# A change to a kernel

A Trainium2 kernel in raw Bass. Each change is traced through the code before it is run; then its result is given, and at the end why.

## The inputs

From the reference program:

~~~python
D_MODEL = 1024
BATCH = 1
SEQ = 256
DEPTH = 2
D_FF = 2816
D_POOL = 256
POOL_WINDOWS = (2, 4, 8, 16)
POOL_GROUP = D_POOL // len(POOL_WINDOWS)
D_CONV = 256
CONV_WIDTH = 3
NA_HEADS = 8
NA_HEAD_DIM = 64
D_NA = NA_HEADS * NA_HEAD_DIM
D_MIX = D_POOL + D_CONV + D_NA
GRID_W = 64
NA_ROWS = 8
NA_COLS = 16
D_IN = D_POOL + 3 * D_CONV + 3 * D_NA
ALPHA = (2.0 * DEPTH) ** 0.25
BETA = (8.0 * DEPTH) ** -0.25
LN_EPS = 1e-5
NEG_INF = -1e30
N_MEM = 256
N_BRANCH = 3
NORM_EPS = 1e-6
MLA_HEADS = 8
MLA_NOPE = 64
MLA_ROPE = 32
MLA_V = 64
MLA_Q_RANK = 256
MLA_KV_RANK = 128
ROPE_THETA = 10000.0
Q_BLOCK = 128
MLA_W = MLA_HEADS * MLA_V
GLA_HEADS = 4
GLA_DK = 64
GLA_DV = 128
GLA_GATE_RANK = 16
GLA_GATE_NORM = 16.0
GLA_CHUNK = 64
GLA_W = GLA_HEADS * GLA_DV
RWKV_HEADS = 8
RWKV_N = 64
RWKV_DECAY_RANK = 64
RWKV_ICLR_RANK = 64
RWKV_GATE_RANK = 160
RWKV_GN_EPS = 64e-5
RWKV_W = RWKV_HEADS * RWKV_N
RWKV_COLS = 3 * RWKV_W + RWKV_DECAY_RANK + RWKV_ICLR_RANK + RWKV_GATE_RANK
def setup_inputs(seed=0):
    out = dict(first_inputs(seed))
    for name, value in second_inputs(seed + 1).items():
        if name != "x":
            out[name + "_2"] = value
    return out
def setup_inputs(seed=0):
    import zlib
    import numpy as np
    out = dict(_drawn_inputs(seed))
    spreads = {}
    factors = {'rpb': 8.0,
     'mla_q_norm_2': 5.692,
     'mla_kv_norm_2': 3.02,
     'rwkv_ln_b_2': 14.844,
     'gla_norm_2': 3.162,
     'rwkv_w_decay_2': 4.166,
     'rwkv_a0_2': 3.785,
     'rwkv_k_k_2': 3.687,
     'rwkv_k_a_2': 3.153,
     'rwkv_ln_w_2': 3.571}
    for name, (base, spread) in spreads.items():
        noise = np.random.default_rng([zlib.crc32(name.encode()), seed]).standard_normal(out[name].shape)
        drawn = base * np.exp(spread * noise) if base else spread * noise
        out[name] = __import__('jax').numpy.asarray(drawn.astype(out[name].dtype))
    for name, factor in factors.items():
        out[name] = (out[name] * factor).astype(out[name].dtype)
    return out
~~~

## The kernel

This version passes the check below. Parts that the changes do not touch are left out, as marked.

~~~python
from contextlib import ExitStack
import concourse.bass as bass
import numpy as np
from concourse import mybir
F32 = mybir.dt.float32
F32R = mybir.dt.float32r
I32 = mybir.dt.int32
ACT = mybir.ActivationFunctionType
ALU = mybir.AluOpType
AX = mybir.AxisListType
P = 128
D = 1024
S = 256
LAYERS = 2
KD = D // P
F = 2816
TILES = F // P
ALPHA = (2.0 * LAYERS) ** 0.25
# ... lines 19 to 21 left out
RAW, SPLIT = 6, 3
# ... lines 23 to 36 left out
CHUNK = 64
# ... lines 38 to 44 stand in the diff
TURN1 = 6.28125
# ... lines 46 to 53 left out
def const_layout():
    at, n = {}, 0
# ... lines 56 to 59 left out
        at[name] = n
# ... lines 61 to 98 left out
def build(nc, a, out, stop=None):
    ctx = ExitStack()
    with ctx:
# ... lines 102 to 104 left out
        def sem(name):
            if name not in sems:
                sems[name] = ctx.enter_context(nc.semaphore(name))
            return sems[name]
        WHOLE = ("arrived", "all_arrived", "cleared", "loaded", "stored", "positions_here", "pool_w_cleared", "rope_set", "angle_ready",
                 "rope_sin", "rope_step", "ones_set")
        arrived, all_arrived, cleared, loaded, stored, positions_here, sem_pw, rope_set, _, _, _, ones_set = [sem(n) for n in WHOLE]
        ps = ctx.enter_context(nc.psum_tensor("ps", [P, 8, 512], F32))
# ... lines 113 to 119 left out
        zT = sb("zT", [P, KD, S])
        yT = sb("yT", [P, KD, S])
# ... lines 122 to 124 left out
        work = sb("work", [P, 16 * S])
# ... lines 126 to 135 left out
        def view(lo, *shape, of=None):
            n = int(np.prod(shape))
            v = (arena if of is None else of)[:, lo:lo + n]
            names = "abcd"[:len(shape)]
            return v if len(shape) == 1 else v.rearrange(
                f"p ({' '.join(names)}) -> p {' '.join(names)}", **dict(zip(names[1:], shape[1:])))
# ... lines 142 to 160 left out
        pool_w = view(13444, 2, P)
# ... lines 162 to 167 stand in the diff
        w_alpha = view(12288, S)
# ... lines 169 to 195 left out
        rw_a = view(15744, 4, S)
# ... lines 197 to 203 stand in the diff
        rw_pow = yT[:, 0:4, :].rearrange("p a (k t) -> p a k t", k=4)
        rw_t = yT[:, 4:6, :].rearrange("p a (k t) -> p a k t", k=4)
        rw_x = yT[:, 6, :].rearrange("p (k t) -> p k t", k=4)
        rw_u = yT[:, 7, :].rearrange("p (k t) -> p k t", k=4)
# ... lines 208 to 210 left out
        mem_k = view(2048, KD, S)
# ... lines 212 to 217 stand in the diff
        E_FILL = E_IN + 2 * FIRST_SLOTS
        C1_FFN1, C1_IN, C1_OUT, C1_FFN2 = range(0, 16, 4)
        C_FFN1, C_IN, C_AB, C_RW, C_OUT, C_KV, C_Q, C_O, C_FFN2 = 0, 4, 8, 12, 14, 18, 22, 26, 30
# ... lines 221 to 224 left out
        def sp_load(sp, e, src, it=0):
            if e >= RAW:
                sp.wait_ge(sem("split_low"), e - RAW + 1 + it * RAW)
# ... lines 228 to 248 left out
        def three(o, left, right, first, last, **kw):
            (lh, ll), (rh, rl) = left, right
            nc.tensor.matmul(o, lh, rh, start=first, stop=False, **kw)
            nc.tensor.matmul(o, lh, rl, start=False, stop=False, **kw)
            return nc.tensor.matmul(o, ll, rh, start=False, stop=last, **kw)
        def piece(e, k=KD):
            return [w[:, e % SPLIT, :].rearrange("p (k c) -> p k c", k=k) for w in (w_hi, w_lo)]
        def at2(pair, *index):
            return [v[index] for v in pair]
        ALL = slice(None)
        given = (in_hi, in_lo)
        def pe_ffn(pe, n, e0, chunk):
# ... lines 261 to 263 left out
                    pe.wait_ge(sem("split_low"), e + 1 + it * RAW)
# ... lines 265 to 267 left out
                            pe.wait_ge(sem("in_ready"), chunk + k // 2 + 1)
                        mm = three(ps[:, 4 + j % 2, i * S:(i + 1) * S], at2(w, ALL, k, ALL), at2(given, ALL, k, ALL),
                                   k == 0, k == KD - 1)
                    mm.then_inc(sem("piece_used"), 1)
            def down(j, it=0, last=False):
                e = e0 + (FFN_PIECES - 1 if last else 3 * j + 4)
                pe.wait_ge(sem("split_low"), e + 1 + it * RAW)
                pe.wait_ge(sem("hidden_ready"), n * TILES + j + 1 + it * 2)
                w = piece(e, 1)
# ... lines 277 to 283 stand in the diff
            with pe.Fori(0, TILES // 2 - 1) as it:
                for j in (2, 3):
# ... lines 286 to 291 stand in the diff
                q = q0 + i
                if q >= 4:
                    pe.wait_ge(sem("linear_taken"), q - 3)
                for products in group(4 + q % 4, e):
                    pe.wait_ge(sem("split_low"), e + 1)
                    seen = 0
                    for k, o, left, right, first, last in products:
                        if e == e0 and k // 2 == seen:
                            seen += 1
                            pe.wait_ge(sem("in_ready"), chunk + seen)
                        mm = three(o, left, right, first, last, skip_group_check=True)
                    mm.then_inc(sem("piece_used"), 1)
                    e += 1
# ... lines 305 to 307 left out
        def tokens(bank, e):
# ... lines 309 to 330 stand in the diff
                    pe.wait_ge(sem(tag), chunk + k // 2 + 1)
                mm = nc.tensor.matmul(ps[:, bank, 0:S], ones[:, 0:P], src[:, k, :], start=(k == 0), stop=(k == KD - 1))
# ... lines 333 to 336 left out
        def two_tiles(bank):
            return ps[:, bank, :].rearrange("p (c t) -> p c t", c=2)
        def pe_attention(pe, tag, heads, scores, values, fill=lambda n: None):
            for i in range(heads + 3):
# ... lines 341 to 361 left out
                if 0 <= h < heads:
# ... lines 363 to 365 left out
                    for o, v in values(h):
                        for kt in range(HALF):
                            mm = nc.tensor.matmul(o, v(kt), att_pT[:, h % 2, kt, :], start=(kt == 0),
                                                  stop=(kt == HALF - 1))
                    mm.then_inc(sem(tag + "_values"), 1)
        def act_split(act, e, it=0):
            act.wait_ge(HERE[e % RAW], 16 * (e // RAW + 1) + it * 16)
            if e >= SPLIT:
                act.wait_ge(sem("piece_used"), e - SPLIT + 1 + it * RAW)
            nc.scalar.activation(w_hi[:, e % SPLIT, :], raw[:, e % RAW, :], ACT.Copy).then_inc(sem("split_high"), 1)
        def act_in_split(act, n, src, ready, tile=0):
            for c in range(src.shape[1] // 2):
                ready(c)
                nc.scalar.activation(in_hi[:, tile + 2 * c:tile + 2 * c + 2, :], src[:, 2 * c:2 * c + 2, :], ACT.Copy)\
                    .then_inc(sem("in_high"), 1)
# ... lines 381 to 383 left out
                    act.wait_ge(sem("piece_used"), e0 + e + 1 + it * RAW)
# ... lines 385 to 405 left out
        def act_linear(act, q0, e0, dests, square=False):
            for i, dst in enumerate(dests):
                e = e0 + 2 * i
                act_split(act, e + SPLIT)
                act.wait_ge(sem("piece_used"), e + 2)
# ... lines 411 to 413 left out
                nc.scalar.activation(dst, src, ACT.Copy).then_inc(sem("linear_taken"), 1)
# ... lines 415 to 432 stand in the diff
                if q < FILL_GLA + 4:
                    c = (q - FILL_GLA - 2) * S
                    return gla_v[:, :, c:c + S], ACT.Copy
                for first, end, dst, f in ((FILL_GLA + 4, FILL_RWKV, gla_g, ACT.Copy),
                                           (FILL_RWKV, FILL_GATES, rz[:, :, 1:], ACT.Copy),
                                           (FILL_GATES, MIX_SLOTS, gates, ACT.Sigmoid)):
                    if first <= q < end:
                        return dst[:, 2 * (q - first):2 * (q - first) + 2, :], f
# ... lines 441 to 450 left out
        def act_attention(act, tag, heads, outs, take=lambda n: None):
# ... lines 452 to 474 left out
            def link(self, ins):
                self.n += 1
                ins.then_inc(self.sem, 1)
                self.eng.wait_ge(self.sem, self.n)
        def low_part(eng, e, it=0):
            eng.wait_ge(sem("split_high"), e + 1 + it * RAW)
            eng.tensor_tensor(w_lo[:, e % SPLIT, :], raw[:, e % RAW, :],
                                                 w_hi[:, e % SPLIT, :].bitcast(F32), ALU.subtract)\
                .then_inc(sem("split_low"), 1)
        def pool_low(pool, e0, n):
            if e0:
                pool.wait_ge(sem("split_low"), e0)
# ... lines 487 to 494 left out
            pool.wait_ge(sem("split_high"), E_FILL)
            for e in range(E_FILL, E_BRANCH + SPLIT):
                pool.wait_ge(HERE[e % RAW], 16 * (e // RAW + 1))
                pool.wait_ge(sem("piece_used"), e - SPLIT + 1)
                pool.tensor_tensor(w_hi[:, e % SPLIT, :], raw[:, e % RAW, :], one, ALU.mult).then_inc(sem("split_high"), 1)
                low_part(pool, e)
        def dve_in_split(dve, n, src, produce=None, tile=0):
            chunks = src.shape[1] // 2
            if produce is not None:
                produce(0)
            for c in range(chunks):
                if produce is not None and c + 1 < chunks:
                    produce(c + 1)
                dve.wait_ge(sem("in_high"), n + c + 1)
                lo, hi = tile + 2 * c, tile + 2 * c + 2
                nc.vector.tensor_tensor(in_lo[:, lo:hi, :], src[:, 2 * c:2 * c + 2, :], in_hi[:, lo:hi, :].bitcast(F32),
                                        ALU.subtract).then_inc(sem("in_ready"), 1)
# ... lines 512 to 525 left out
            dve.wait_ge(sem("split_low"), e0 + SPLIT)
# ... lines 527 to 532 left out
        def dve_ln(dve, steps, n, bank, alpha, y, ready, chunk=None):
            pairs = [slice(2 * c, 2 * c + 2) for c in range(KD // 2)]
            for c, two in enumerate(pairs):
                ready(c)
                nc.vector.scalar_tensor_tensor(zT[:, two, :], xT[:, two, :], alpha, y(c), ALU.mult, ALU.add)\
                    .then_inc(sem("ln_in"), 1)
            dve.wait_ge(sem("stat_sum"), 2 * n + 1)
            dve.wait_ge(sem("ln_in"), 4 * n + 4)
            for two in pairs:
                nc.vector.scalar_tensor_tensor(zT[:, two, :], over_two(ps[:, bank, 0:S]), -1.0 / D, zT[:, two, :], ALU.mult,
                                               ALU.add)\
                    .then_inc(sem("ln_centred"), 1)
            dve_inverse(dve, steps, n)
            dve.wait_ge(sem("ln_centred"), 4 * n + 4)
            g, b = V1["ln_g"] + n * KD, V1["ln_b"] + n * KD
            def produce(c):
                steps.link(nc.vector.tensor_tensor(zT[:, pairs[c], :], zT[:, pairs[c], :], over_two(rstd[:, :]), ALU.mult))
                for k in (2 * c, 2 * c + 1):
                    ins = nc.vector.tensor_scalar(xT[:, k, :], zT[:, k, :], vec1[:, g + k:g + k + 1],
                                                  vec1[:, b + k:b + k + 1], ALU.mult, ALU.add)
                ins.then_inc(sem("x_ready"), 1)
            if chunk is not None:
                dve_in_split(dve, chunk, xT, produce)
            else:
                for c in range(KD // 2):
                    produce(c)
# ... lines 559 to 589 left out
        def act_rms(act, n, src, ready):
            for c in range(KD // 2):
                ready(c)
                nc.scalar.activation(sq[:, 2 * c:2 * c + 2, :], src(c), ACT.Square).then_inc(sem("rms_square"), 1)
        def act_rms_std(act, n):
            act_std(act, n, n, RMS_BANK[n], "eps_rms")
        def dve_rms(dve, steps, n, src, gain, dst, chunk, tag="in_raw"):
# ... lines 597 to 629 left out
            pe.wait_ge(sem("linear_taken"), FIRST_SLOTS)
# ... lines 631 to 655 left out
            act.wait_ge(sem("linear_taken"), 2)
# ... lines 657 to 685 left out
            dve.wait_ge(sem("linear_taken"), 3)
# ... lines 687 to 696 left out
        GLA_AT = [CHUNK * i * (i + 1) // 2 for i in range(CHUNKS)]
# ... lines 698 to 712 left out
            pe.wait_ge(sem("mla_out"), MLA_HEADS)
            pe.wait_ge(sem("filling_taken"), FILL_GLA + 4 - FIRST_SLOTS)
# ... lines 715 to 751 left out
            act.wait_ge(sem("filling_taken"), FILL_RWKV - FIRST_SLOTS)
# ... lines 753 to 759 left out
        def dve_gla(dve, steps):
# ... lines 761 to 775 left out
            dve.wait_ge(sem("filling_taken"), FILL_GLA + 2 - FIRST_SLOTS)
            for i in range(CHUNKS):
                n, at = CHUNK * (i + 1), GLA_AT[i]
# ... lines 779 to 781 left out
            for h in range(GLA_HEADS):
                dve.wait_ge(sem("gla_scores"), h + 1)
# ... lines 784 to 789 stand in the diff
                ins = nc.vector.scalar_tensor_tensor(o_gla[:, 2 * b:2 * b + 2, :],
# ... lines 791 to 794 left out
            nc.vector.tensor_tensor(o_gla, o_gla, gla_g[:, :, :], ALU.mult).then_inc(sem("gla_done"), 1)
        POWERS = 5
        W = CHUNK
        HEADS = [(t, slice(64 * half, 64 * half + 64)) for t in range(4) for half in range(2)]
# ... lines 799 to 803 left out
        def four(bank):
            return ps[:, bank, 0:4 * W].rearrange("p (t c) -> p t c", t=4)
        def pe_rwkv(pe, fill):
# ... lines 807 to 816 left out
            fill(1)
# ... lines 818 to 838 stand in the diff
                                         keys[o, t, at], rw_pr[o, t, :, at], start=True, stop=True)
                    mm = nc.tensor.matmul(ps[o, 7, t * W:(t + 1) * W], rw_pr[o, t, 0, at], rw_bh[o, t, at], start=True,
# ... lines 841 to 844 left out
                def power(i, t, o):
# ... lines 846 to 851 stand in the diff
                        pe.wait_ge(sem("rw_pow_b"), (POWERS - 1) * n + i - 1)
                    for t, o in HEADS:
                        a, b = power(i - 1, t, o)
                        mm = nc.tensor.matmul(ps[o, 0, t * W:(t + 1) * W], b, a, start=True, stop=True)
# ... lines 856 to 863 stand in the diff
                    for t, o in HEADS:
# ... lines 865 to 889 stand in the diff
            pe_halves(pe, lambda t: rw_kk[:, t, :], 0).then_inc(sem("gn_mean"), 1)
            pe.wait_ge(sem("rw_bonus"), 1)
            pe.wait_ge(sem("rw_state"), CHUNKS + 1)
# ... lines 893 to 896 left out
                mm = nc.tensor.matmul(o, w_rgate[32:64, 1, t * P:(t + 1) * P], rz[32:64, 14, 1:], start=False, stop=True)
# ... lines 898 to 903 stand in the diff
# ... lines 904 to 918 left out
            nc.scalar.activation(zT[:, 0:4, :], bank2(0), ACT.Sqrt, bias=cst("eps_0", 1)).then_inc(sem("rw_norm_root"), 1)
# ... lines 920 to 922 left out
# ... lines 923 to 950 stand in the diff
            dve.wait_ge(sem("gla_out"), 1)
            diff = view(0, 15, S, of=work)
            steps.link(nc.vector.tensor_tensor(diff, rz[:, :, 0:S], rz[:, :, 1:], ALU.subtract))
            for t in range(15):
                lo, n = (0, P) if t < 14 else (32, 32)
                nc.vector.scalar_tensor_tensor(rz[lo:lo + n, t, 1:], diff[lo:lo + n, t, :], col2("rwkv_mu", t, n, lo),
                                               rz[lo:lo + n, t, 1:], ALU.mult, ALU.add).then_inc(sem("rw_mixed"), 1)
            dve.wait_ge(sem("rw_mixed"), 15)
# ... lines 959 to 964 stand in the diff
            for t in range(4):
                ins = nc.vector.tensor_tensor_scan(rw_L[:, t, 1:], ones[:, :], rw_tmp[:, t, :], 0.0, ALU.mult, ALU.add)
# ... lines 967 to 981 left out
            for t in range(4):
                ins = nc.vector.tensor_scalar(zT[:, t, :], rw_a[:, t, :], -1.0, col2("rwkv_k_a", t), ALU.add, ALU.mult)
# ... lines 984 to 992 left out
            nc.vector.tensor_copy(rw_tmp[:, 0, 0:1], rw_st[:, 0, 0:1]).then_inc(sem("rw_scaled"), 1)
# ... lines 994 to 1007 stand in the diff
                for b in range(2):
                    ins = nc.vector.tensor_tensor(rw_g[:, b], ps[:, 4 + 2 * b, :].rearrange("p (h c) -> p h c", h=4),
# ... lines 1010 to 1014 left out
                for i in range(1, POWERS + 1):
                    if i < POWERS:
                        dve.wait_ge(sem("rw_pow"), POWERS * n + i)
                        nc.vector.tensor_copy(rw_pow[:, 2 * (i % 2) + 1], four(1)).then_inc(sem("rw_pow_b"), 1)
                    dve.wait_ge(sem("rw_inv_mm"), POWERS * n + i)
                    if i > 1:
# ... lines 1021 to 1026 stand in the diff
                steps.link(nc.vector.tensor_tensor(rw_st[:, :, :], rw_st[:, :, :], edge(2, n), ALU.mult))
                nc.vector.tensor_tensor(rw_st[:, :, :], rw_st[:, :, :], four(5), ALU.add).then_inc(sem("rw_state"), 1)
                dve.wait_ge(sem("rw_state"), n + 2)
            for t in range(4):
                ins = nc.vector.scalar_tensor_tensor(rw_bh[:, t, :], r[:, t, :], col2("rwkv_r_k", t), k[:, t, :], ALU.mult,
                                                     ALU.mult)
            ins.then_inc(sem("rw_bonus"), 1)
# ... lines 1034 to 1039 stand in the diff
            for t in range(4):
# ... lines 1041 to 1059 left out
        def _(pe):
# ... lines 1061 to 1072 left out
                pe.wait_ge(sem("linear_taken"), 10)
# ... lines 1074 to 1085 left out
            with pe.Fori(0, LAYERS) as l:
# ... lines 1087 to 1091 left out
                fill = Filling(pe)
                pe_mla(pe, fill)
                pe_gla(pe, fill)
                pe_rwkv(pe, fill)
# ... lines 1096 to 1110 stand in the diff
                pe_rms(pe, 4)
                pe.wait_ge(sem("linear_taken"), Q_KV)
# ... lines 1113 to 1118 left out
                pe.wait_ge(sem("linear_taken"), Q_O)
# ... lines 1120 to 1132 left out
        def _(act):
# ... lines 1134 to 1171 left out
            with act.Fori(0, LAYERS) as l:
                x_pair = lambda c: xT[:, 2 * c:2 * c + 2, :]
                act_rms(act, 0, x_pair, lambda c: act.wait_ge(rope_set, 1))
                act_rms_std(act, 0)
                for e in range(SPLIT):
                    act_split(act, e)
# ... lines 1178 to 1184 stand in the diff
                act_in_split(act, C_IN, zT, in_raw(1))
                for e in range(E_IN + SPLIT, E_FILL):
                    act_split(act, e)
                act.wait_ge(sem("rz_cleared"), 1)
                for q, dst in enumerate((c_q, None, k_rope)):
                    act.wait_ge(sem("piece_used"), E_IN + 2 * q + 2)
                    two = ps[:, 4 + q, :].rearrange("p (c t) -> p c t", c=2)
                    if q == 1:
                        nc.scalar.activation(c_kv[:, 0, :], two[:, 0, :], ACT.Copy).then_inc(sem("narrow_taken"), 1)
                        nc.scalar.activation(rz[:, 14, 1:], two[:, 1, :], ACT.Copy).then_inc(sem("linear_taken"), 1)
                    else:
                        nc.scalar.activation(dst[:, :, :], two, ACT.Copy).then_inc(sem("linear_taken"), 1)
                take = Taking(act)
# ... lines 1198 to 1217 stand in the diff
                act_in_split(act, C_OUT, merged, lambda c: act.wait_ge(sem("merged"), c + 1))
                act_linear(act, Q_OUT, E_OUT, [yT[:, 2 * i:2 * i + 2, :] for i in range(4)], square=True)
                def mem_normed(c):
                    act.wait_ge(sem("mem_ready"), c + 1)
                    act.wait_ge(sem("piece_used"), E_KV)
# ... lines 1223 to 1236 left out
                def out_ready(c):
                    act_split(act, E_O + 2 * c + SPLIT)
                    act.wait_ge(sem("piece_used"), E_O + 2 * c + 2)
# ... lines 1240 to 1242 left out
                act_rms(act, 7, x_pair, lambda c: act.wait_ge(sem("x_ready"), 8 + c + 1))
# ... lines 1244 to 1250 stand in the diff
        def _(dve):
# ... lines 1252 to 1254 left out
            with dve.Fori(0, LAYERS) as l:
                steps = Steps(dve, "vector_step")
                dve_in_split(dve, C1_FFN1, xT)
                nc.vector.memset(pool_in[:, :, :], 0.0).then_inc(sem("pool_pads"), 1)
# ... lines 1259 to 1265 stand in the diff
                steps.link(nc.vector.tensor_tensor(sum4[:, :, 0:n - 3], sum2[:, :, 0:n - 3], sum2[:, :, 2:n - 1], ALU.add))
# ... lines 1267 to 1269 left out
                for g, (w, sums) in enumerate(zip(POOL_W, (sum2[:, 0], sum4[:, 0], sum8[:, 0], sum16[:, 0]))):
                    o = 64 * (g % 2)
                    lo = POOL_PAD - w // 2
                    ins = nc.vector.tensor_tensor(pooled[o:o + 64, g // 2, :], sums[o:o + 64, lo:lo + S],
# ... lines 1274 to 1277 left out
                dve.wait_ge(sem("linear_taken"), 4)
# ... lines 1279 to 1296 left out
                dve_in_split(dve, C1_OUT, mix1)
# ... lines 1298 to 1304 stand in the diff
            steps.link(nc.vector.tensor_scalar(sq[:, 0, :], pos_i[:, :], cst("inv_freq", 1), None, ALU.mult))
# ... lines 1306 to 1317 left out
            with dve.Fori(0, LAYERS) as l:
# ... lines 1319 to 1324 left out
                dve_rms(dve, steps, 2, xT, lambda k: col2("norm_g", 2 * KD + k), zT, C_IN)
# ... lines 1326 to 1348 stand in the diff
                dve_rms(dve, steps, 5, xT, lambda k: col2("norm_g", 4 * KD + k), zT, C_Q)
# ... lines 1350 to 1357 left out
        def _(pool):
# ... lines 1359 to 1442 left out
def host_arrays(i):
    L = LAYERS
# ... lines 1445 to 1468 left out
    last = np.zeros((L, P), mu.dtype)
# ... lines 1470 to 1494 left out
~~~

## The check

Each version is built for the chip and then run in the instruction-level simulator with its race detector on. The run must end, and the outputs must be finite and agree with the reference within bounds. A version can fail by a data race, a semaphore race, a deadlock, NaN or inf, wrong values, a read of memory that it has not written, or a refusal by the build. The simulator fills memory that was never written with NaN and refuses most reads of bytes that still belong to an earlier tile. The race detector takes semaphore waits and drains, with what follows from them, as order. Queue order serves between TensorE's matmuls and transposes, except in the row-tile case below; on another engine it does not order a compute instruction's write after an earlier compute instruction's read, whatever the distance. It also counts as data races, when nothing orders them, two engines on one PSUM bank and 32-partition quadrant, reads included; two matmuls from different row tiles of one tiling mode into one bank and quadrant; and two Pool instructions in which different Q7 cores both read or both write the same 16 partitions, the cores being counted from each operand's start partition. A wait on an engine's compute instruction covers its earlier compute instructions. Most reads of SBUF or PSUM bytes last written under another tensor's name are refused, padding included.

## Change 1, to the kernel above

~~~diff
--- before.py
+++ after.py
@@ -38,7 +38,7 @@
 CHUNKS = S // CHUNK
 MIX_SLOTS, FIRST_SLOTS = 28, 3
 FILL_GLA, FILL_RWKV, FILL_GATES = 3, 9, 16
-Q_IN, Q_BRANCH, Q_OUT, Q_KV, Q_Q, Q_O = 0, 3, 15, 19, 27, 31
+Q_IN, Q_BRANCH, Q_OUT, Q_KV, Q_Q, Q_O = 0, 3, 7, 11, 19, 23
 MLA_HEADS, MEM_HEADS, GLA_HEADS, RWKV_HEADS = 8, 4, 4, 8
 PI = float(np.pi)
 ROUND = 1.5 * 2.0 ** 23
@@ -162,6 +162,7 @@
         na_raw = view(16384, NA_HEADS * STRIPS, GRID)
         gates = view(0, 3 * KD, S)
         branch_in = view(6144, 3, 4, S)
+        two_branches = branch_in[:, 0:2].rearrange("p b k t -> p (b k) t")
         o_mla, o_gla, o_rwkv = (branch_in[:, b] for b in range(3))
         w_uq = view(9216, 2, 1024)
         w_ukv = view(11264, 1024)
@@ -197,7 +198,7 @@
         rw_kk = view(16768, 4, S)
         rw_L = view(17792, 4, S + 1)
         rw_edge = view(18820, 3, 4, CHUNKS)
-        rw_c = view(0, 4, 4, CHUNK, of=work)
+        rw_c2 = (view(0, 4, 4, CHUNK, of=work), zT[:, 0:4, :].rearrange("p a (k t) -> p a k t", k=4))
         rw_g = view(1024, 2, 4, 2 * CHUNK, of=work)
         rw_tok = view(2048, 3, 4, CHUNK, of=work)
         rw_st = view(22928, 4, CHUNK)
@@ -212,6 +213,8 @@
         mem_v = view(4096, 2, D)
         mem_o = view(6144, KD, S)
         merged = gates[:, 0:KD, :]
+        y_mla = yT[:, :, :]
+        y_gla = view(0, KD, S, of=work)
         E1_FFN1, E1_IN, E1_OUT, E1_FFN2, E1_END = np.cumsum([0, FFN_PIECES, 20, 8, FFN_PIECES]).tolist()
         E_FFN1, E_IN, E_BRANCH, E_OUT, E_KV, E_Q, E_O, E_FFN2, E_END = \
             np.cumsum([0, FFN_PIECES, 2 * MIX_SLOTS, 12, 8, 16, 8, 8, FFN_PIECES]).tolist()
@@ -277,7 +280,10 @@
                 for i in range(KD):
                     mm = three(ps[:, i // 2, (i % 2) * S:(i % 2 + 1) * S], at2(w, ALL, 0, slice(i * P, (i + 1) * P)),
                                at2((hid_hi, hid_lo), ALL, j % 2, ALL), j == 0 and i % 2 == 0, last, skip_group_check=True)
-                mm.then_inc(sem("piece_used"), 1)
+                    if last and i % 2:
+                        mm.then_inc(sem("ffn_out"), 1)
+                if not last:
+                    mm.then_inc(sem("piece_used"), 1)
             gate_up(0)
             gate_up(1)
             down(0)
@@ -286,6 +292,7 @@
                     gate_up(j, it)
                     down(j - 1, it)
             down(TILES - 1, last=True)
+            pe.sem_inc(sem("piece_used"), 1)
         def pe_linear(pe, q0, e0, groups, chunk, chunks=4):
             e = e0
             for i, group in enumerate(groups):
@@ -309,22 +316,44 @@
             return [[(k, ps[:, bank, t * S:(t + 1) * S], at2(given, ALL, k, slice(t * P, (t + 1) * P)),
                       at2(piece(e + c, KD // 2), ALL, k - KD // 2 * c, ALL), k == 0 and t == 0, k == KD - 1)
                      for t in range(HALF) for k in range(KD // 2 * c, KD // 2 * (c + 1))] for c in range(2)]
+        def branch(tile):
+            def group(bank, e):
+                return [[(tile + k, ps[:, bank, c * S:(c + 1) * S], at2(piece(e, 4), ALL, k, slice(c * P, (c + 1) * P)),
+                          at2(given, ALL, tile + k, ALL), k == 0, k == 3) for c in range(2) for k in range(4)]]
+            return group
+        def pe_branches(pe):
+            pe.wait_ge(sem("filling_taken"), MIX_SLOTS - FIRST_SLOTS)
+            for i in range(8):
+                e = E_BRANCH + i
+                if i >= 2:
+                    pe.wait_ge(sem("branch_taken"), i - 1)
+                if i % 4 == 0:
+                    pe.wait_ge(sem("in_ready"), C_AB + 2 + i // 2)
+                pe.wait_ge(sem("split_low"), e + 1)
+                for _, o, left, right, first, last in branch(i // 4 * 4)(2 + i % 2, e)[0]:
+                    mm = three(o, left, right, first, last)
+                mm.then_inc(sem("piece_used"), 1)
         class Filling:
             def __init__(self, pe):
-                self.pe, self.e = pe, E_FILL
-            def __call__(self, n):
-                for e in range(self.e, min(self.e + n, E_BRANCH)):
+                self.pe, self.quarter = pe, 0
+            def __call__(self, pieces):
+                end = min(self.quarter + int(4 * pieces), 4 * (E_BRANCH - E_FILL))
+                for x in range(self.quarter, end):
+                    i, part = divmod(x, 4)
+                    e = E_FILL + i
                     q, c = divmod(e - E_IN, 2)
-                    if c == 0 and q >= FIRST_SLOTS + 2:
-                        self.pe.wait_ge(sem("filling_taken"), q - FIRST_SLOTS - 1)
-                    self.pe.wait_ge(sem("split_low"), e + 1)
+                    if part == 0:
+                        if c == 0 and q >= FIRST_SLOTS + 2:
+                            self.pe.wait_ge(sem("filling_taken"), q - FIRST_SLOTS - 1)
+                        self.pe.wait_ge(sem("split_low"), e + 1)
                     layout = tokens if FILL_GLA + 2 <= q < FILL_GLA + 4 else features
-                    for _, o, left, right, first, last in layout(2 + q % 2, e - c)[c]:
+                    for _, o, left, right, first, last in layout(2 + q % 2, e - c)[c][2 * part:2 * part + 2]:
                         mm = three(o, left, right, first, last, skip_group_check=True)
-                    mm.then_inc(sem("piece_used"), 1)
-                    self.e = e + 1
+                    if part == 3:
+                        mm.then_inc(sem("piece_used"), 1)
+                self.quarter = end
             def until(self, slot):
-                self(E_IN + 2 * slot - self.e)
+                self(2 * (slot - FIRST_SLOTS) - self.quarter / 4)
         def pe_stat(pe, bank, src, tag, chunk):
             for k in range(KD):
                 if k % 2 == 0:
@@ -415,18 +444,18 @@
                 act_split(act, e + 1 + SPLIT)
         class Taking:
             def __init__(self, act):
-                self.act, self.e = act, E_FILL
-            def __call__(self, n):
-                for e in range(self.e, min(self.e + n, E_BRANCH)):
-                    self.e = e + 1
-                    q, c = divmod(e - E_IN, 2)
-                    if c:
-                        self.act.wait_ge(sem("piece_used"), e + 1)
-                        dst, f = self.dest(q)
-                        nc.scalar.activation(dst, ps[:, 2 + q % 2, :].rearrange("p (c t) -> p c t", c=2), f)\
-                            .then_inc(sem("filling_taken"), 1)
+                self.act, self.quarter = act, 0
+            def __call__(self, pieces):
+                end = min(self.quarter + int(4 * pieces), 4 * (E_BRANCH - E_FILL))
+                for x in range(self.quarter // 8, end // 8):
+                    q = FIRST_SLOTS + x
+                    self.act.wait_ge(sem("piece_used"), E_FILL + 2 * x + 2)
+                    dst, f = self.dest(q)
+                    nc.scalar.activation(dst, ps[:, 2 + q % 2, :].rearrange("p (c t) -> p c t", c=2), f)\
+                        .then_inc(sem("filling_taken"), 1)
+                self.quarter = end
             def until(self, slot):
-                self(E_IN + 2 * slot - self.e)
+                self(2 * (slot - FIRST_SLOTS) - self.quarter / 4)
             def dest(self, q):
                 if q < FILL_GLA + 2:
                     return (gla_q, gla_k)[q - FILL_GLA][:, :, :], ACT.Copy
@@ -784,6 +813,7 @@
                 nc.vector.tensor_tensor(gla_at[:, h, 0:256], ps[:, 4 + h, 0:256], cst("gla_full", 256), ALU.mult)
                 nc.vector.tensor_tensor(gla_at[0:64, h, 256:384], ps[0:64, 4 + h, 256:384], cst("gla_half", P, 64), ALU.mult)\
                     .then_inc(sem("gla_masked"), 1)
+        def dve_gla_end(dve, steps):
             dve.wait_ge(sem("gla_std"), 1)
             steps.link(nc.vector.reciprocal(zT[:, 0:4, :], zT[:, 0:4, :]))
             for b in range(2):
@@ -818,21 +848,21 @@
             pe.wait_ge(sem("rw_square"), 1)
             pe.wait_ge(sem("gla_done"), 1)
             pe_halves(pe, lambda t: sq[:, t, :], 0).then_inc(sem("rw_norm"), 1)
-            fill(4)
+            fill(7)
             pe.wait_ge(sem("rw_scaled"), 1)
             pe.wait_ge(sem("rw_sigmoid"), 8)
             for n in range(CHUNKS):
                 at = slice(n * W, (n + 1) * W)
                 pe.wait_ge(sem("rw_chunk_in"), n + 1)
-                if n:
-                    pe.wait_ge(sem("rw_y_taken"), n)
-                    pe.wait_ge(sem("rw_state"), n + 1)
+                rw_c = rw_c2[n % 2]
                 for t, o in HEADS:
                     for b, src in enumerate((rz[o, 8 + t, 1 + n * W:1 + (n + 1) * W], rw_c[o, 2, t, :], rw_c[o, 3, t, :])):
                         col = (b % 2) * 4 * W + t * W
                         mm = nc.tensor.matmul(ps[o, b // 2, col:col + W], src, const[o, CONST["ident"] + o.start:
                                               CONST["ident"] + o.stop], start=True, stop=True)
                 mm.then_inc(sem("rw_turned"), 1)
+                if n:
+                    pe.wait_ge(sem("rw_y_taken"), n)
                 for t, o in HEADS:
                     for bank, keys in ((4, rw_bh), (6, rw_kh)):
                         nc.tensor.matmul(ps[o, bank, 2 * W * t:2 * W * (t + 1)].rearrange("p (a c) -> p a c", a=2),
@@ -846,6 +876,12 @@
                     return (rw_pow[o, 2 * (i % 2), t, :],
                             rw_pow[o, 2 * (i % 2) + 1, t, :] if i else rw_g[o, 0, t, 0:W])
                 pe.wait_ge(sem("rw_tok"), 2 * (n + 1))
+                pe.wait_ge(sem("rw_state"), n + 1)
+                for t, o in HEADS:
+                    x = ps[o, 7, t * W:(t + 1) * W]
+                    nc.tensor.matmul(x, rw_c[o, 0, t, :], rw_st[o, t, :], start=True, stop=False)
+                    mm = nc.tensor.matmul(x, rw_g[o, 1, t, 0:W], rw_tok[o, 0, t, :], start=False, stop=True)
+                mm.then_inc(sem("rw_x"), 1)
                 for i in range(1, POWERS + 1):
                     if i > 1:
                         pe.wait_ge(sem("rw_pow_a"), POWERS * n + i - 1)
@@ -856,8 +892,7 @@
                         if i < POWERS:
                             mm = nc.tensor.matmul(ps[o, 1, t * W:(t + 1) * W], a, b, start=True, stop=True)
                     mm.then_inc(sem("rw_pow"), 1)
-                    if i in (2, 4):
-                        fill(1)
+                    fill(0.25)
                     pe.wait_ge(sem("rw_pow_a"), POWERS * n + i)
                     if i > 1:
                         pe.wait_ge(sem("rw_inv"), POWERS * n + i - 1)
@@ -865,25 +900,25 @@
                         mm = nc.tensor.matmul(ps[o, 5, t * W:(t + 1) * W], power(i, t, o)[0], rw_t[o, (i - 1) % 2, t, :],
                                               start=True, stop=True)
                     mm.then_inc(sem("rw_inv_mm"), 1)
-                for t, o in HEADS:
-                    x = ps[o, 7, t * W:(t + 1) * W]
-                    nc.tensor.matmul(x, rw_c[o, 0, t, :], rw_st[o, t, :], start=True, stop=False)
-                    mm = nc.tensor.matmul(x, rw_g[o, 1, t, 0:W], rw_tok[o, 0, t, :], start=False, stop=True)
-                mm.then_inc(sem("rw_x"), 1)
                 pe.wait_ge(sem("rw_x_taken"), n + 1)
                 pe.wait_ge(sem("rw_inv"), POWERS * (n + 1))
                 for t, o in HEADS:
                     mm = nc.tensor.matmul(ps[o, 0, t * W:(t + 1) * W], rw_t[o, POWERS % 2, t, :], rw_x[o, t, :], start=True,
                                           stop=True)
                 mm.then_inc(sem("rw_u"), 1)
+                for t, o in HEADS:
+                    y, state = ps[o, 4, t * W:(t + 1) * W], ps[o, 5, t * W:(t + 1) * W]
+                    nc.tensor.matmul(y, rw_st[o, t, :], rw_c[o, 1, t, :], start=(t == 0), stop=False, skip_group_check=True)
+                    nc.tensor.matmul(y, rw_tok[o, 0, t, :], rw_g[o, 1, t, W:2 * W], start=False, stop=False,
+                                     skip_group_check=True)
+                    nc.tensor.matmul(state, rw_tok[o, 1, t, :], rw_tok[o, 0, t, :], start=(t == 0), stop=False,
+                                     skip_group_check=True)
                 pe.wait_ge(sem("rw_u_taken"), n + 1)
                 for t, o in HEADS:
                     y, state = ps[o, 4, t * W:(t + 1) * W], ps[o, 5, t * W:(t + 1) * W]
-                    nc.tensor.matmul(y, rw_st[o, t, :], rw_c[o, 1, t, :], start=True, stop=False)
-                    nc.tensor.matmul(y, rw_u[o, t, :], rw_g[o, 0, t, W:2 * W], start=False, stop=False)
-                    nc.tensor.matmul(y, rw_tok[o, 0, t, :], rw_g[o, 1, t, W:2 * W], start=False, stop=True)
-                    nc.tensor.matmul(state, rw_tok[o, 2, t, :], rw_u[o, t, :], start=True, stop=False)
-                    mm = nc.tensor.matmul(state, rw_tok[o, 1, t, :], rw_tok[o, 0, t, :], start=False, stop=True)
+                    nc.tensor.matmul(y, rw_u[o, t, :], rw_g[o, 0, t, W:2 * W], start=False, stop=True, skip_group_check=True)
+                    mm = nc.tensor.matmul(state, rw_tok[o, 2, t, :], rw_u[o, t, :], start=False, stop=True,
+                                          skip_group_check=True)
                 mm.then_inc(sem("rw_y"), 1)
             fill.until(MIX_SLOTS)
             pe.wait_ge(sem("rw_y_taken"), CHUNKS)
@@ -898,6 +933,7 @@
             mm.then_inc(sem("rw_gate"), 1)
             pe.wait_ge(sem("gn_square"), 1)
             pe_halves(pe, lambda t: sq[:, t, :], 0).then_inc(sem("gn_var"), 1)
+            pe_branches(pe)
         def act_rwkv(act, take):
             take.until(FILL_GATES)
             act.wait_ge(sem("rw_mixed"), 15)
@@ -923,28 +959,37 @@
             nc.scalar.activation(rw_edge[:, 0:2], rw_edge[:, 0:2], ACT.Exp, scale=-DECAY_SCALE)
             nc.scalar.activation(rw_pr[:, :, 0, :], rw_pr[:, :, 0, :], ACT.Exp, scale=-DECAY_SCALE)\
                 .then_inc(sem("rw_decay"), 1)
-            take(4)
+            take(7)
             for n in range(CHUNKS):
                 act.wait_ge(sem("rw_turned"), n + 1)
                 nc.scalar.activation(rw_tok[:, 0:2], ps[:, 0, :].rearrange("p (b t c) -> p b t c", b=2, t=4), ACT.Copy)\
                     .then_inc(sem("rw_tok"), 1)
                 nc.scalar.activation(rw_tok[:, 2], four(1), ACT.Copy).then_inc(sem("rw_tok"), 1)
                 take(1)
+                act.wait_ge(sem("rw_x"), n + 1)
+                nc.scalar.activation(rw_x, four(7), ACT.Copy).then_inc(sem("rw_x_taken"), 1)
                 for i in range(1, POWERS + 1):
                     act.wait_ge(sem("rw_pow"), POWERS * n + i)
                     nc.scalar.activation(rw_pow[:, 2 * (i % 2)], four(0), ACT.Copy).then_inc(sem("rw_pow_a"), 1)
-                    if i in (2, 4):
-                        take(1)
-                act.wait_ge(sem("rw_x"), n + 1)
-                nc.scalar.activation(rw_x, four(7), ACT.Copy).then_inc(sem("rw_x_taken"), 1)
+                    take(0.25)
                 act.wait_ge(sem("rw_y"), n + 1)
                 nc.scalar.activation(rw_kk[:, :, n * W:(n + 1) * W], four(4), ACT.Copy).then_inc(sem("rw_y_taken"), 1)
             take.until(MIX_SLOTS)
+            def heads_done(c):
+                act.wait_ge(*((sem("mla_out"), MLA_HEADS) if c < 2 else (sem("gla_done"), 1)))
+                act.wait_ge(sem("piece_used"), E_BRANCH)
+            act_in_split(act, C_AB, two_branches, heads_done)
             act.wait_ge(sem("gn_centred"), 1)
             nc.scalar.activation(sq[:, 0:4, :], rw_kk[:, :, :], ACT.Square).then_inc(sem("gn_square"), 1)
             act.wait_ge(sem("gn_var"), 1)
             nc.scalar.activation(zT[:, 4:8, :], bank2(0), ACT.Sqrt, bias=cst("eps_gn", 1), scale=1.0 / 64)\
                 .then_inc(sem("gn_std"), 1)
+            act.wait_ge(sem("split_high"), E_BRANCH + SPLIT)
+            for i in range(8):
+                act_split(act, E_BRANCH + i + SPLIT)
+                act.wait_ge(sem("piece_used"), E_BRANCH + i + 1)
+                dst = (y_mla, y_gla)[i // 4][:, 2 * (i % 4):2 * (i % 4) + 2, :]
+                nc.scalar.activation(dst, two_tiles(2 + i % 2), ACT.Copy).then_inc(sem("branch_taken"), 1)
         def dve_rwkv(dve, steps):
             r, k, v = (rz[:, 4 * i:4 * i + 4, 1:] for i in range(3))
             dve.wait_ge(sem("filling_taken"), FILL_GATES - FIRST_SLOTS)
@@ -959,6 +1004,8 @@
             for t in range(4):
                 nc.vector.tensor_scalar(rw_kk[:, t, :], k[:, t, :], col2("rwkv_k_k", t), None, ALU.mult)\
                     .then_inc(sem("rw_kk_raw"), 1)
+            dve_gla_end(dve, steps)
+            dve.wait_ge(sem("gla_done"), 1)
             steps.link(nc.vector.memset(rw_L[:, :, 0:1], 0.0))
             steps.link(nc.vector.memset(rw_st[:, :, :], 0.0))
             dve.wait_ge(sem("rw_sigmoid"), 8)
@@ -994,14 +1041,14 @@
             dve.sem_inc(sem("rw_state"), 1)
             def edge(e, n):
                 return rw_edge[:, e, :, n:n + 1].broadcast_to([P, 4, W])
-            for n in range(CHUNKS):
-                at = slice(n * W, (n + 1) * W)
-                if n:
-                    dve.wait_ge(sem("rw_y"), n)
+            def chunk_in(n):
+                at, rw_c = slice(n * W, (n + 1) * W), rw_c2[n % 2]
                 nc.vector.tensor_tensor(rw_c[:, 0], rw_pr[:, :, 0, at], edge(0, n), ALU.mult)
                 nc.vector.tensor_tensor(rw_c[:, 1], rw_pr[:, :, 1, at], edge(0, n), ALU.mult)
                 nc.vector.tensor_tensor(rw_c[:, 2], rw_kh[:, :, at], edge(1, n), ALU.mult)
                 nc.vector.tensor_tensor(rw_c[:, 3], rw_bh[:, :, at], edge(1, n), ALU.mult).then_inc(sem("rw_chunk_in"), 1)
+            chunk_in(0)
+            for n in range(CHUNKS):
                 dve.wait_ge(sem("rw_grams"), n + 1)
                 def blocks(name, w):
                     return cst(name, w).rearrange("p (o c) -> p o c", o=1).broadcast_to([P, 4, w])
@@ -1021,6 +1068,8 @@
                         dve.wait_ge(sem("rw_inv"), POWERS * n + i - 1)
                     nc.vector.tensor_tensor(rw_t[:, i % 2], four(5), rw_t[:, (i - 1) % 2], ALU.add)\
                         .then_inc(sem("rw_inv"), 1)
+                    if i == 1 and n + 1 < CHUNKS:
+                        chunk_in(n + 1)
                 dve.wait_ge(sem("rw_u"), n + 1)
                 nc.vector.tensor_copy(rw_u, four(0)).then_inc(sem("rw_u_taken"), 1)
                 dve.wait_ge(sem("rw_y"), n + 1)
@@ -1034,6 +1083,7 @@
             dve.wait_ge(sem("gn_mean"), 1)
             steps.link(nc.vector.tensor_scalar(zT[:, 0:4, :], bank2(0), 1.0 / 64, None, ALU.mult))
             nc.vector.tensor_tensor(rw_kk[:, :, :], rw_kk[:, :, :], zT[:, 0:4, :], ALU.subtract).then_inc(sem("gn_centred"), 1)
+            dve_in_split(dve, C_AB, two_branches)
             dve.wait_ge(sem("gn_std"), 1)
             steps.link(nc.vector.reciprocal(zT[:, 0:4, :], zT[:, 4:8, :]))
             steps.link(nc.vector.tensor_tensor(rw_kk[:, :, :], rw_kk[:, :, :], zT[:, 0:4, :], ALU.mult))
@@ -1096,15 +1146,7 @@
                 pe.wait_ge(sem("mla_out"), MLA_HEADS)
                 pe.wait_ge(sem("gla_done"), 1)
                 pe.wait_ge(sem("rw_done"), 1)
-                def branch(tile):
-                    def group(bank, e):
-                        return [[(tile + k, ps[:, bank, c * S:(c + 1) * S],
-                                  at2(piece(e, 4), ALL, k, slice(c * P, (c + 1) * P)), at2(given, ALL, tile + k, ALL),
-                                  k == 0, k == 3) for c in range(2) for k in range(4)]]
-                    return group
-                pe.wait_ge(sem("in_ready"), C_AB + 4)
-                pe_linear(pe, Q_BRANCH, E_BRANCH, [branch(0)] * 4 + [branch(4)] * 4, C_AB)
-                pe_linear(pe, Q_BRANCH + 8, E_BRANCH + 8, [branch(0)] * 4, C_RW)
+                pe_linear(pe, Q_BRANCH, E_BRANCH + 8, [branch(0)] * 4, C_RW)
                 pe_rms(pe, 3)
                 pe_linear(pe, Q_OUT, E_OUT, [features] * 2, C_OUT)
                 pe_linear(pe, Q_OUT + 2, E_OUT + 4, [features] * 2, C_OUT)
@@ -1178,7 +1220,7 @@
                 in_raw = lambda n: lambda c: act.wait_ge(sem("in_raw"), 4 * n + c + 1)
                 act_in_split(act, C_FFN1, zT, in_raw(0))
                 act_ffn(act, 0, E_FFN1, E_END)
-                act_rms(act, 1, two_tiles, lambda c: act.wait_ge(sem("piece_used"), E_IN))
+                act_rms(act, 1, two_tiles, lambda c: act.wait_ge(sem("ffn_out"), c + 1))
                 act_rms_std(act, 1)
                 act_rms(act, 2, x_pair, lambda c: act.wait_ge(sem("x_ready"), c + 1))
                 act_rms_std(act, 2)
@@ -1198,20 +1240,11 @@
                 act_mla(act, take)
                 act_gla(act, take)
                 act_rwkv(act, take)
-                def heads_done(c):
-                    if c == 0:
-                        act.wait_ge(sem("mla_out"), MLA_HEADS)
-                    elif c == 2:
-                        act.wait_ge(sem("gla_done"), 1)
-                act_in_split(act, C_AB, branch_in[:, 0:2].rearrange("p b k t -> p (b k) t"), heads_done)
-                act.wait_ge(sem("split_high"), E_BRANCH + SPLIT)
-                for e in range(E_BRANCH, E_BRANCH + 4):
-                    act_split(act, e + SPLIT)
                 def rwkv_done(c):
                     act.wait_ge(sem("rw_done"), 1)
                     act.wait_ge(sem("piece_used"), E_BRANCH + 4)
                 act_in_split(act, C_RW, o_rwkv, rwkv_done)
-                for e in range(E_BRANCH + 4, E_OUT):
+                for e in range(E_BRANCH + 8, E_OUT):
                     act_split(act, e + SPLIT)
                 act_rms(act, 3, lambda c: mem_n[:, 2 * c:2 * c + 2, :], lambda c: act.wait_ge(sem("mem_here"), 16))
                 act_rms_std(act, 3)
@@ -1244,7 +1277,7 @@
                 act_rms_std(act, 7)
                 act_in_split(act, C_FFN2, zT, in_raw(3))
                 act_ffn(act, 1, E_FFN2, E_END)
-                act_rms(act, 8, two_tiles, lambda c: act.wait_ge(sem("piece_used"), E_END))
+                act_rms(act, 8, two_tiles, lambda c: act.wait_ge(sem("ffn_out"), 4 + c + 1))
                 act_rms_std(act, 8)
                 layer_end(act, l + 1 + LAYERS)
         @block.vector
@@ -1259,7 +1292,7 @@
                 steps.link(nc.vector.memset(conv_z[:, :, :], 0.0))
                 dve_ffn(dve, 0, E1_FFN1)
                 dve.wait_ge(sem("vec_here"), 16)
-                dve_ln(dve, steps, 0, 6, 2 * ALPHA, two_tiles, lambda c: dve.wait_ge(sem("piece_used"), E1_IN), C1_IN)
+                dve_ln(dve, steps, 0, 6, 2 * ALPHA, two_tiles, lambda c: dve.wait_ge(sem("ffn_out"), c + 1), C1_IN)
                 dve.wait_ge(sem("linear_taken"), 1)
                 n = S + 2 * POOL_PAD
                 steps.link(nc.vector.tensor_tensor(sum2[:, :, 0:n - 1], pool_in[:, :, 0:n - 1], pool_in[:, :, 1:n], ALU.add))
@@ -1298,7 +1331,7 @@
                 dve_ln(dve, steps, 1, 0, ALPHA, lambda c: two_tiles(4 + (10 + c) % 4),
                        lambda c: dve.wait_ge(sem("piece_used"), E1_OUT + 2 * c + 2), C1_FFN2)
                 dve_ffn(dve, 1, E1_FFN2)
-                dve_ln(dve, steps, 2, 6, 2 * ALPHA, two_tiles, lambda c: dve.wait_ge(sem("piece_used"), E1_END))
+                dve_ln(dve, steps, 2, 6, 2 * ALPHA, two_tiles, lambda c: dve.wait_ge(sem("ffn_out"), 4 + c + 1))
                 layer_end(dve, l + 1)
             steps = Steps(dve, "rope_step")
             dve.wait_ge(positions_here, 16)
@@ -1326,23 +1359,22 @@
                 dve_mla(dve, steps)
                 dve_gla(dve, steps)
                 dve_rwkv(dve, steps)
-                dve_in_split(dve, C_AB, branch_in[:, 0:2].rearrange("p b k t -> p (b k) t"))
                 dve_in_split(dve, C_RW, o_rwkv)
                 dve.wait_ge(sem("filling_taken"), MIX_SLOTS - FIRST_SLOTS)
-                for b in range(3):
-                    for i in range(4):
-                        q = Q_BRANCH + 4 * b + i
-                        dve.wait_ge(sem("piece_used"), E_BRANCH + 4 * b + i + 1)
-                        two = ps[:, 4 + q % 4, :].rearrange("p (c t) -> p c t", c=2)
-                        g = gates[:, b * KD + 2 * i:b * KD + 2 * i + 2, :]
-                        nc.vector.tensor_tensor(g, g, two, ALU.mult).then_inc(sem("linear_taken"), 1)
-                        if b:
-                            total = merged[:, 2 * i:2 * i + 2, :]
-                            dve.wait_ge(sem("linear_taken"), q + 1)
-                            ins = nc.vector.tensor_tensor(total, total, g, ALU.add)
-                            ins.then_inc(sem("merged" if b == 2 else "merged_two"), 1)
-                            if b == 1:
-                                dve.wait_ge(sem("merged_two"), i + 1)
+                gates_b = [gates[:, b * KD:(b + 1) * KD, :] for b in range(3)]
+                for b, y in enumerate((y_mla, y_gla)):
+                    dve.wait_ge(sem("branch_taken"), 4 * b + 4)
+                    steps.link(nc.vector.tensor_tensor(gates_b[b], gates_b[b], y, ALU.mult))
+                steps.link(nc.vector.tensor_tensor(merged, merged, gates_b[1], ALU.add))
+                for i in range(4):
+                    q = Q_BRANCH + i
+                    two = slice(2 * i, 2 * i + 2)
+                    dve.wait_ge(sem("piece_used"), E_BRANCH + 8 + i + 1)
+                    nc.vector.tensor_tensor(gates_b[2][:, two, :], gates_b[2][:, two, :], two_tiles(4 + q % 4), ALU.mult)\
+                        .then_inc(sem("linear_taken"), 1)
+                    dve.wait_ge(sem("linear_taken"), q + 1)
+                    nc.vector.tensor_tensor(merged[:, two, :], merged[:, two, :], gates_b[2][:, two, :], ALU.add)\
+                        .then_inc(sem("merged"), 1)
                 dve_in_split(dve, C_OUT, merged)
                 dve_rms(dve, steps, 3, mem_n, lambda k: col2("mem_norm", k), mem_n, C_KV, "mem_ready")
                 dve_residual(dve, steps, 4, 1, lambda c: yT[:, 2 * c:2 * c + 2, :], lambda k: col2("norm_g", 3 * KD + k), 1.0)
~~~

### Trace

1. Hunks in order.
- Q constants: `Q_OUT..Q_O` drop by 8.
- New views: `two_branches`, `rw_c2` (work 0..1023 and `zT[:, 0:4]`), `y_mla` (yT), `y_gla` (work 0..2047).
- `down`: the last piece increments `ffn_out` per bank, and `pe.sem_inc` raises `piece_used`.
- `pe_branches`: banks 2 and 3, semaphore `branch_taken`.
- `Filling` and `Taking` count quarter pieces.
- `dve_gla_end` is split off and called inside `dve_rwkv`.
- `pe_rwkv`: `rw_x` earlier, waits moved, y and state groups split in two.
- `act_rwkv`: matching order, C_AB split, branch copies.
- `dve_rwkv`: `chunk_in(n + 1)` at power 1 of chunk n; C_AB low parts.
- Main blocks: branch code reduced to RWKV; `ffn_out` waits; the merge rewritten.

2. Counts. `linear_taken` now receives 3 (IN) + 4 (RWKV) = 7 = `Q_OUT`. Then 7+4=11, 11+8=19 and 19+4=23 match. All moved by 8, so `4 + q % 4` is unchanged. RWKV slots are q=3..6, banks 7,4,5,6; q=4 waits `linear_taken` 1. These agree.

3. Last FFN piece. Matmuls i=1,3,5,7 finish banks 0..3 and give `ffn_out` 1..4; the second FFN gives 5..8. Readers wait `c + 1` or `4 + c + 1`, each on its own bank c. Reading bank 0 while PE writes bank 1 uses different banks.

4. `pe.sem_inc(sem("piece_used"), 1)` stands after that last matmul. Can a weight slot be overwritten too early? `act_split(E_IN + 2)` waits `piece_used >= E_IN` and rewrites slot (E_IN+2)%3, which is the last down's slot. Its place in `act_ffn` is left out, and it may precede the `ffn_out` waits. The Trainium skill's PSUM page warns that an increment on a trailing sequencer instruction fires at dispatch, not completion. The check, however, says that a wait on an engine's compute instruction covers its earlier compute instructions. Whether this counts as such an instruction is not settled by the printed lines. It remains the weakest ordering found.

5. Quarter counting. Each piece has 8 products: `tokens` gives HALF*4 = 8, and `[2*part:2*part+2]` covers 0..7 over parts 0..3. `piece_used` is raised at part 3 only. Taking slot x at `end // 8` waits `E_FILL + 2x + 2`, both pieces of the slot. At `fill(0.25)` in power i, PE may need the slot two back, which Activation takes no later than its own power i-1. Activation's take in power i needs pieces that PE issued before waiting `rw_pow_a`. No cycle appears. A negative `until` would now move `quarter` back; the earlier callers are partly left out, while `until(MIX_SLOTS)` only goes forward.

6. `rw_c2`. Chunk 0 uses work, chunk 1 uses zT. Could `chunk_in(1)` overwrite zT still being read? It follows `rw_grams` 1, which PE gives after `rw_scaled`, so earlier Vector zT work is complete. `chunk_in(2)` during n=1 rewrites the work half that PE read in chunk 0; Vector already waited `rw_y` 1. `chunk_in(3)` during n=2 follows `rw_y` 2. After the loop, the mean into zT follows `rw_y` 4. Closed.

7. PE without the early waits. Turning chunk n+1 writes banks 0 and 1. Bank 0's reader gave `rw_u_taken` n+1, and bank 1's readers gave `rw_pow_b` 4(n+1) or `rw_tok`, waited for earlier. Grams then use banks 4, 6 and 7, after `rw_y_taken` n; bank 7 was freed by `rw_x_taken`, bank 6 by the masking before powers. Bank 5 is not written until after `rw_state >= n + 1`. For n=0, value 1 comes from `dve.sem_inc`, after `rw_st`'s memset was linked.

8. Early `rw_x`. It reads `rw_g[:, 1]` and writes bank 7 while the mask reads could be open. Power 1 reads `rw_g[:, 0]` with no shown wait besides `rw_tok` and `rw_state`, so a mask wait must lie in left-out lines 841-844, ahead of this point. Activation takes `rw_x` before the powers, and PE gives it before them, so order agrees.

9. Split y and state groups. Start is at t=0 for each 64-partition half. It clears the whole bank on that half's quadrants; t=1..3 find clear bits and overwrite their own 64 columns, then later matmuls add. That is the skill's one-`first_mm` idiom. All `rw_inv` reads of bank 5 and the gram reads of bank 4 precede it.

10. Branches. Activation's C_AB split waits `piece_used >= E_BRANCH`, so in_hi is free; Vector's low parts wait `in_high`. Branch 0 uses bank 2, after `filling_taken` 25; i>=2 waits `branch_taken` i-1. In-ready waits are C_AB+2 at i=0 and C_AB+4 at i=4. Activation's weight splits run E_BRANCH+3..+10, then from +11: no gap. C_RW reuses tiles 0..3 after `piece_used` E_BRANCH+4. `y_mla` overwrites rw_pow/t/x/u after `gn_centred`; `y_gla` overwrites rw_c/rw_g after `rw_y`.

11. Could PE, Activation and Vector block on C_AB? Vector gives `gn_centred` before waiting `in_high`; Activation splits C_AB before waiting `gn_centred`; PE gives `gn_var` before `pe_branches`. No cycle.

12. `dve_gla_end` moved. `rw_mixed` no longer implies the gate product is complete, so LoRA work may start beside it. PE waits `gla_done` before writing bank 0, and Vector waits it before `rw_L`. The placement of `gla_g` and the LoRA banks are left out, so an overlap is not shown.

13. Merge. The two gate products and their sum are linked; each bank product waits `piece_used` E_BRANCH+8+i+1, and the sum waits `linear_taken` q+1. Every y byte is written before `branch_taken` 4 or 8.

14. Weighing: no fault is certain on the printed lines. The riskiest access is the rewrite of the last down's weight slot behind `pe.sem_inc`; it closes by `act.wait_ge(sem("piece_used"), e - SPLIT + 1 + it * RAW)` if the increment follows PE's earlier matmuls. A data race there is the main alternative. The forecast is a pass.

Verdict before the run: it passes the check (chance of passing: 62 in 100).

### Result

The version failed with a semaphore race.

~~~text
SemaphoreRace: PE (I-394) increments semaphore 120:piece_used from 65 to 66 and is not ordered after Activation (I-6628)'s wait for it >= 65, which can be met by PE (I-365) (incremented it to 65) and also by this update: on hardware the wait may pass after either.
~~~

## Trying a fix

Step 4 names this ordering. PE I-394 is likely `pe.sem_inc(sem("piece_used"), 1)`, from 65 to 66; nothing makes it follow matmul I-365, which gave 65. PE must first wait for its final `ffn_out` increment, 4 or 8, whose matmul covers I-365.

~~~diff
--- before.py
+++ after.py
@@ -293,4 +293,5 @@
                     down(j - 1, it)
             down(TILES - 1, last=True)
+            pe.wait_ge(sem("ffn_out"), 4 * n + 4)
             pe.sem_inc(sem("piece_used"), 1)
         def pe_linear(pe, q0, e0, groups, chunk, chunks=4):
~~~

The wait completes only after the last down matmul, so the increment to 66 follows the one to 65 and also protects the weight slot. The counts 4 and 8 match the readers' `c + 1` and `4 + c + 1`. PE waits only on its own issued matmul, so no cycle arises. The left-out reset of `ffn_out` and an RWKV or scratch overlap hidden by this early failure remain the risks. Chance of passing: 77 in 100.

The patched version passed the check.

The run confirms that waiting for the last down's final `ffn_out` increment before `pe.sem_inc` cures the fault; the patched version was not run on a chip. It also shows that the counts 4 and 8 serve in both layers. PE gives up issuing later work until that matmul completes. The increment could instead go on the final matmul itself, with readers of bank 3 waiting on `piece_used`; `ffn_out` would then rise by three per FFN, and the second FFN's readers of banks 0 to 2 would wait for `3 + c + 1`.

## Why change 1 failed

The deciding rule is in the Trainium skill's PSUM page: semaphore operations run on the sequencer, which waits only for earlier instructions to be dispatched. An increment that a `>=` wait did not count is safe when ordered after that wait or after the increments it counted. Before the change the final matmul carried the increment, and matmuls complete in program order.

By that page a chip could be harmed (not run): a weight slot could be overwritten while `down(20)` or the last down still reads it.

The trace in hindsight. Step 4 reached the place but did not resolve it. It set against the page's warning the rule that a wait on an engine's compute instruction covers its earlier compute instructions. That rule needs an increment that fires when an engine instruction completes, as `ffn_out` has and a bare `sem_inc` has not.

It also tested only the wait for 66, on the last down's slot. The wait for 65 was not traced. `down(20)` uses piece `e0 + 3 * 20 + 4`, number 64 in the first FFN, so its last matmul raises `piece_used` to 65; the last `down` uses `e0 + FFN_PIECES - 1`, number 65, and the bare `sem_inc` stands for its count of 66. If the bare increment fires while `down(20)` is in flight, it can be the one that meets a wait for 65. By the printed `act_split`, such a wait guards the slot of piece 64 before piece 67 is written there.

Step 14 closed with an unproved "if" and named a data race as the alternative; the class was a semaphore race. Step 3's bank counts hold.

To carry over. When a change moves a semaphore increment off an engine instruction onto a separate `sem_inc` after it, check every wait on the preceding counts as well as the new one: unless a wait for their completion or an explicit drain stands before it, the bare increment is not ordered after instructions still in flight.
